# A change to a kernel

A Trainium2 kernel in raw Bass. Each change is traced through the code before it is run; then its result is given, and at the end why.

## The inputs

From the reference program:

~~~python
D_MODEL = 1024
BATCH = 1
SEQ = 1024
DEPTH = 1
N_META = 16
EPS = 1e-6
N_BRANCH = 4
POOL_WINDOWS = (2, 4, 8, 16)
POOL_GROUP = 64
POOL_W = POOL_GROUP * 4
MLA_HEADS = 8
QK_NOPE = 64
QK_ROPE = 32
V_DIM = 64
Q_RANK = 256
KV_RANK = 128
ROPE_THETA = 10000.0
MLA_W = MLA_HEADS * V_DIM
Q_BLOCK = 128
CONF_W = 256
CONF_K = 31
SC_W = 256
SC_K = 3
IN_SPLITS = (POOL_W, POOL_W,
             Q_RANK, KV_RANK, QK_ROPE, MLA_W,
             2 * CONF_W, CONF_W,
             3 * SC_W, SC_W,
             N_BRANCH * D_MODEL)
IN_W = sum(IN_SPLITS)
N_MEM = 256
D_MIX = D_MODEL
ML_HEADS = 4
ML_DH = D_MIX // 2 // ML_HEADS
ML_W = ML_HEADS * ML_DH
ML_CHUNK = 64
CONV_W = 4
FX_HEADS = 8
FX_DH = (D_MIX - ML_W) // FX_HEADS
FX_W = FX_HEADS * FX_DH
X_HEADS = 4
X_DH = D_MODEL // X_HEADS
D_FF = 4 * D_MODEL
IN_SIZES = (2 * ML_W, ML_W, ML_W, ML_HEADS, ML_HEADS, FX_W, FX_W, FX_W, FX_HEADS)
IN_COLS = 4 * ML_W + 2 * ML_HEADS + 3 * FX_W + FX_HEADS
def setup_inputs(seed=0):
    out = dict(first_inputs(seed))
    for name, value in second_inputs(seed + 1).items():
        if name != "x":
            out[name + "_2"] = value
    return out
def setup_inputs(seed=0):
    import zlib
    import numpy as np
    out = dict(_drawn_inputs(seed))
    spreads = {}
    factors = {'gate_bias': 8.0,
     'q_norm_g': 8.0,
     'kv_norm_g': 8.0,
     'conf_dw_b': 4.3,
     'conf_ln_g': 2.965,
     'conf_ln_b': 7.571,
     'ml_conv_b_2': 8.0,
     'ml_b_i_2': 64.0,
     'ml_b_f_2': 42.072,
     'fx_b_f_2': 34.928,
     'ln_x_2': 6.886,
     'ln_mem_2': 4.911}
    for name, (base, spread) in spreads.items():
        noise = np.random.default_rng([zlib.crc32(name.encode()), seed]).standard_normal(out[name].shape)
        drawn = base * np.exp(spread * noise) if base else spread * noise
        out[name] = __import__('jax').numpy.asarray(drawn.astype(out[name].dtype))
    for name, factor in factors.items():
        out[name] = (out[name] * factor).astype(out[name].dtype)
    return out
~~~

## The kernel

This version passes the check below. Parts that the changes do not touch are left out, as marked.

~~~python
from contextlib import ExitStack, contextmanager
import numpy as np
import concourse.bass as bass
from concourse import mybir
F32 = mybir.dt.float32
F32R = mybir.dt.float32r
ALU = mybir.AluOpType
ACT = mybir.ActivationFunctionType
AX = mybir.AxisListType
ds = bass.ds
P = 128
D = 1024
KT = D // P
S = 1024
ST = S // P
META = 16
L = META + S
HB = 512
NEG = -1.0e30
EPS = 1e-6
# ... lines 21 to 43 left out
FIRST = {}
_n = 0
for _name, _it, _w in SEGMENTS:
    FIRST[_name] = _n
# ... lines 48 to 57 left out
GROWS = ("pre", "post", "ln1", "lnx", "lnmem", "ln2", "lnf")
# ... lines 59 to 63 left out
class Steps:
    def __init__(self, order, banks, first):
        self.order, self.first = order, first
        self.keys = [first + (qb + 1) * P for qb in order]
        self.blocks = [qb + 1 + (1 if first else 0) for qb in order]
        self.chunks = [-(-nb // 4) for nb in self.blocks]
        self.cum = [0]
        for st in range(16):
            self.cum.append(self.cum[-1] + self.chunks[st % ST])
        self.per = self.cum[16]
        self.bank = banks
        self.width = [-(-n // HB) for n in self.keys]
# ... lines 76 to 87 left out
TILES = (4, 5, 6, 7, 0, 1, 2, 3)
HALVES = {"w_o": 0, "ml_v": 2, "fx_v": 3, "w_out": 4, "w_xo": 6, "ffn": 8}
class Chain:
    def __init__(self, eng, sem):
        self.eng, self.sem, self.n, self.base = eng, sem, 0, 0
# ... lines 93 to 97 left out
    def loop(self, i, iterations, per):
        n0 = self.n
        self.base, self.n = i * per + n0, 0
        yield
        assert self.n == per, (self.n, per)
        self.base, self.n = 0, n0 + iterations * per
def block_kernel(nc, x_d, meta_d, units_d, vecs_d, grows_d, consts_d, rope_d, poolw_d, mem_d, out_d):
# ... lines 105 to 112 left out
    with ctx:
# ... lines 114 to 117 left out
        A_hi = sb("A_hi", [P, KT, L], F32R)
        A_lo = sb("A_lo", [P, KT, L], F32R)
# ... lines 120 to 125 left out
        pool_w = sb("pool_w", [P, 2, P])
        stat = sb("stat", [P, 96])
# ... lines 128 to 143 left out
        def vec(name, j=0, rows=slice(0, P)):
            c = VEC[name] + j
            return vecs[rows, c:c + 1]
        X = xr("X", 0, [P, ST, D])
        M = xr("M", 0, [P, KT, S])
        mix = xr("mix", 0, [P, KT, S])
# ... lines 150 to 190 left out
        sc_hi = ar("sc_hi", 33024, [P, 2, S], F32R)
        sc_lo = ar("sc_lo", 41216, [P, 2, S], F32R)
# ... lines 193 to 195 left out
        pool_p = ar("pool_p", 16640, [P, 2, S])
        pool_sil = ar("pool_sil", 24832, [P, 2, S])
        pool_hi = ar("pool_hi", 0, [P, 2, S], F32R)
# ... lines 199 to 201 left out
        post_sq = ar("post_sq", 37120, [P, HB])
        ln1_t = norm_temps("ln1", 41216)
# ... lines 204 to 214 left out
        conv = ar("conv", 66752, [P, 2, S])
# ... lines 216 to 227 left out
        x_o = ar("x_o", 38912, [P, KT, S])
        mem_x = ar("mem_x", 74944, [P, 2, D])
        mem_hi = ar("mem_hi", 53376, [P, KT, 256], F32R)
        mem_lo = ar("mem_lo", 61568, [P, KT, 256], F32R)
        mem_t_ = (ar("lnmem_g", 69760, [P, D]), mem_x, ar("lnmem_sq", 61568, [P, D]))
        lnx_t = norm_temps("lnx", 16384)
        ln2_t = norm_temps("ln2", 0)
# ... lines 235 to 239 left out
        ps = ctx.enter_context(nc.psum_tensor("ps", [P, 8, HB], F32))
        def pair(k):
            return ps[:, 2 * k:2 * k + 2, :]
# ... lines 243 to 246 left out
        consts_in, meta_in, late_in, x_in = sem("consts_in"), sem("meta_in"), sem("late_in"), [sem(f"x_in{c}") for c in range(4)]
        in_evac = sem("in_evac")
        in_evac_v = sem("in_evac_v")
        s_norm = {k: sem(f"norm_{k}") for k in ("g", "std", "xn", "tr", "hi", "lo")}
        NORM = {"pre": (0, 0), "ln1": (9, 16), "lnmem": (17, 32), "lnx": (19, 48), "ln2": (27, 64)}
# ... lines 252 to 259 left out
        s_mla, s_fx = asems("mla", ("proj", "projV", "hi")), asems("fx", ())
        cz, cln_f, cln_m, cln_sq, cln_col, cln_std, cln_diag, cln_bc, cln_n, cln_s, cln_f2, cln_hi, cln_lo = (
            sem(f"conf_{k}") for k in ("z", "conv", "mean", "sq", "col", "std", "diag", "bc", "norm", "silu", "prod", "hi", "lo"))
        g_sig, g_mul = sem("gate_sig"), sem("gate_mul")
        GATED = {"mla": 0, "conf": KT, "sc": 2 * KT, "pool": 3 * KT}
        sc_f, sc_h, sc_l = sem("sc_f"), sem("sc_h"), sem("sc_l")
        pl_p, pl_mm, pl_f, pl_h, pl_l = (sem(f"pool_{k}") for k in ("p", "mm", "f", "h", "l"))
        sp_hi, sp_lo = sem("split_hi"), sem("split_lo")
        SPLIT = {"m": 0, "mix": KT, "xo": 2 * KT}
        x_moved = sem("x_moved")
        y_sq, y_cp, y_std, post_g_in, x_new = sem("y_sq"), sem("y_cp"), sem("y_std"), sem("post_g_in"), sem("x_new")
        y_new = sem("y_new")
        sw = {k: sem(f"sweep_{k}") for k in ("ml_v", "fx_v", "w_out", "w_xo", "ffn")}
# ... lines 273 to 278 left out
        xa = {k: sem(f"xa_{k}") for k in ("k", "v", "q", "sc", "nm", "p", "pn", "t", "pt", "vh", "o", "out")}
# ... lines 280 to 283 left out
        def _(sp):
# ... lines 285 to 305 left out
        def _(pool):
            def low(n, slot):
                pool.wait_ge(w_hi_ready, n + 1)
                nc.gpsimd.tensor_tensor(w_lo[:, slot, :], w_raw[:, slot, :], w_hi[:, slot, :].bitcast(F32),
                                        ALU.subtract).then_inc(w_lo_ready, 1)
            def lows(a, b):
                if a % 2:
                    low(a, 1)
                    a += 1
                with pool.Fori(0, (b - a) // 2) as i:
                    low(i * 2 + a, 0)
# ... lines 317 to 323 stand in the diff
                nc.gpsimd.tensor_tensor(X[:, t, :], X[:, t, :], Y[:, t, :], ALU.add).then_inc(x_new, 1)
            lows(split, UNITS)
        @block.tensor
        def _(pe):
            def passes(outs, slot, off, kts, m, hi, lo, step=P, first=True, final=True):
                last = None
                for j, k in enumerate(kts):
                    o = off + j * step
                    for q, (w, v) in enumerate(((w_hi, hi), (w_hi, lo), (w_lo, hi))):
# ... lines 333 to 350 left out
            def norm(name, xn, tiles, pairs=(0, 1), free=None, between=None):
                s, (c0, _) = s_norm, NORM[name]
                for o in range(tiles):
                    if free is not None and o < 2:
                        free(o)
                    pe.wait_ge(s["xn"], c0 + o + 1)
                    if o >= 2:
                        pe.wait_ge(s["lo"], c0 + o - 1)
                    transposes(lambda j: xn[:, o % 2, j * P:(j + 1) * P],
                               lambda j: ps[:, 2 * pairs[o % 2] + j // 4, (j % 4) * P:(j % 4 + 1) * P], KT).then_inc(s["tr"], 1)
                    if between is not None:
                        between(o)
# ... lines 363 to 380 left out
            def sweep_unit(n, slot, kp, hi, lo, off, tiles=TILES, free=None, signal=True, bank=0):
                pe.wait_ge(w_lo_ready, n + 1)
                last = None
                for o, t in enumerate(tiles):
                    if kp == 0 and free is not None:
                        free(o)
                    tok = slice(off + t * P, off + (t + 1) * P)
                    for j in range(2):
                        k = 2 * kp + j
                        for q, (v, w) in enumerate(((hi, w_hi), (hi, w_lo), (lo, w_hi))):
                            last = nc.tensor.matmul(ps[:, bank + t, :], v[:, k, tok], w[:, slot, j * HB:(j + 1) * HB],
                                                    start=(k == 0 and q == 0), stop=(k == KT - 1 and q == 2))
                    if kp == 3 and signal and o + 1 < len(tiles):
                        last.then_inc(bank_done, 1)
                last.then_inc(unit_done, 1)
# ... lines 396 to 440 left out
            def attention(i, s, steps, q, k, v_of, p, pT, rows, head_ready, turn_ready):
                first, per, cum = steps.first, steps.per, steps.cum
                def scores(st):
                    hh, qb, n, _, _ = steps.of(st)
# ... lines 445 to 471 left out
                def values(st):
                    hh, qb, _, nb, _ = steps.of(st)
# ... lines 474 to 501 left out
            with pe.Fori(0, 4) as i:
# ... lines 503 to 535 left out
                passes([(ps[:, 5, :], slice(META, META + HB)), (ps[:, 6, :], slice(META + HB, L))],
                       (n0 + 1) % 2, 0, range(KT), P, A_hi, A_lo).then_inc(unit_done, 1)
                turn_output(i, s, 0, mla_o)
            pe.wait_ge(s_mla["res"], 5)
            n0 = FIRST["conf_in"]
            for u in range(6):
                if u in (2, 3):
                    pe.wait_ge(in_evac, 3 + u - 1)
                if u in (4, 5):
# ... lines 545 to 568 stand in the diff
                    pe.wait_ge(in_evac, 7 + {2: 1, 3: 2, 6: 2, 7: 2}[u])
                if u in (4, 5):
                    pe.wait_ge(in_evac_v, u - 3)
                if u in (6, 7):
                    pe.wait_ge(in_evac_v, u - 3)
                unit(n0 + u, (n0 + u) % 2, u % 2, 4 + u % 2 if u < 4 else None)
                if u == 1:
                    pe.wait_ge(cln_f, 1)
                    for t in range(2):
                        for hb in range(2):
# ... lines 579 to 588 left out
                if u == 5:
                    pe.wait_ge(cln_diag, 1)
                    for hb in range(2):
                        last = nc.tensor.matmul(ps[:, 6 + hb, :], ones, c_diag[:, 4 * hb:4 * hb + 4, :], start=True, stop=True)
# ... lines 593 to 595 left out
                pe.wait_ge(in_evac, 9 + (u + 1))
                unit(n0 + u, (n0 + u) % 2, u % 2, 4 + u % 2 if u < 2 else None)
            pe.wait_ge(in_evac, 9 + 6)
# ... lines 599 to 623 stand in the diff
            n0 = FIRST["ml_v"]
            def rows_read(o):
                if o == 4:
                    pe.wait_ge(r_f, 3)
            for kp in range(4):
                sweep_unit(n0 + kp, (n0 + kp) % 2, kp, A_hi, A_lo, META, free=rows_read)
            pe.wait_ge(sw["ml_v"], 4)
# ... lines 631 to 638 left out
            for u in range(2):
                pe.wait_ge(sw["ml_v"], 6 + 2 * u)
# ... lines 641 to 643 left out
            def ml_head(i):
# ... lines 645 to 653 left out
                for tb in range(2):
                    for sb_ in range(4 * tb + 4):
                        c0 = max(sb_ * P, tb * HB)
# ... lines 657 to 686 left out
            for kp in range(4):
                sweep_unit(n0 + kp, (n0 + kp) % 2, kp, A_hi, A_lo, META, tiles=range(ST),
                           free=lambda o: pe.wait_ge(ml["osig"], 4) if o == 4 else
# ... lines 690 to 710 left out
            c0 = NORM["lnx"][0]
# ... lines 712 to 778 left out
            def ffn_group(i, u0):
# ... lines 780 to 786 left out
                for kp in range(4):
                    pe.wait_ge(ff["lo"], i * 8 + (2 * kp + 3))
                    sweep_unit(n + (8 + kp), (n0 + kp) % 2, kp, U_hi, U_lo, 0,
                               free=lambda o: pe.wait_ge(ff["relu"], i * 8 + 8))
                for kp in range(4):
                    sweep_unit(n + (12 + kp), (n0 + kp) % 2, kp, U_hi, U_lo, 0,
                               free=lambda o: pe.wait_ge(sw["ffn"], i * 16 + (8 + o + 1)))
# ... lines 794 to 797 left out
        def _(act):
            chain = Chain(act, act_chain)
            fn = nc.scalar.activation
            def feed(n, slot, half):
                act.wait_ge(w_landed[slot], (half + 1) * 16)
                fn(w_hi[:, slot, :], w_raw[:, slot, :], ACT.Copy).then_inc(w_hi_ready, 1)
            def settle():
                act.sem_inc(settled, 1)
            def after(n_first, i, per, u):
                n = n_first + u
                if isinstance(i, int):
                    n += i * per
                    if n + 2 < UNITS:
                        act.wait_ge(unit_done, n + 1)
                        feed(n + 2, n % 2, (n + 2) // 2)
                else:
                    act.wait_ge(unit_done, i * per + (n + 1))
                    feed(i * per + (n + 2), n % 2, i * (per // 2) + (n + 2) // 2)
            def bank_ready(half, o, unit):
                if o + 1 < ST:
                    act.wait_ge(bank_done, 7 * half + o + 1)
                else:
# ... lines 820 to 847 stand in the diff
            act.dma_start(consts[:, :, :], consts_d).then_inc(consts_in, 16)
            for c in range(4):
                act.dma_start(X[:, 2 * c:2 * c + 2, :], x_t[:, 2 * c:2 * c + 2, :]).then_inc(x_in[c], 16)
            act.dma_start(pool_w[:, :, :], poolw_d).then_inc(late_in, 16)
            act.dma_start(rope[:, :], rope_d).then_inc(late_in, 16)
# ... lines 853 to 856 left out
            chain(fn(pre_t[2][0:META, :], meta_x[0:META, :], ACT.Square, accum_out=stat[0:META, 16:17]))
            fn(stat[0:META, 17:18], stat[0:META, 16:17], ACT.Sqrt, scale=1.0 / D, bias=vec("eps", rows=slice(0, META)))\
                .then_inc(s_norm["std"], 1)
            for t in range(ST + 1):
                if t < ST:
                    act.wait_ge(x_in[t // 2], 16)
                    chain(fn(pre_t[2][:, :], X[:, t, :], ACT.Square, accum_out=stat[:, t:t + 1]))
                    fn(stat[:, 8 + t:9 + t], stat[:, t:t + 1], ACT.Sqrt, scale=1.0 / D, bias=vec("eps")).then_inc(s_norm["std"], 1)
                act.wait_ge(s_norm["tr"], t + 1)
# ... lines 866 to 895 left out
            def attention(i, s, steps, p, pT, scale):
                first, per, cum = steps.first, steps.per, steps.cum
                def probs(st):
# ... lines 899 to 902 left out
                    fn(p[:, st % 2, 0:n], steps.scores(ps, st), ACT.Exp, bias=stat[:, 64 + st:65 + st], scale=scale,
                       accum_out=stat[:, 80 + st:81 + st]).then_inc(s["p"], 1)
# ... lines 905 to 926 left out
            with act.Fori(0, 4) as i, chain.loop(i, 4, 16 + 2):
# ... lines 928 to 941 left out
                fn(mla_k[0:64, 1, META:L], ps[0:64, 5:7, :], ACT.Copy).then_inc(s["projA"], 1)
# ... lines 943 to 947 left out
                act.wait_ge(s["res"], i + 2)
                settle()
                fn(mla_hi[:, ds(i, 1), :].rearrange("p a c -> p (a c)"), mla_tmp[:, :], ACT.Copy).then_inc(s["hi"], 1)
            n0 = FIRST["conf_in"]
            for u in range(6):
                done(n0, 0, 6, u)
                if u < 2:
                    chain(fn(c_gate[:, u, 0:META], ps[:, 4 + u, 0:META], ACT.Sigmoid))
                    fn(c_gate[:, u, META:L], pair(u), ACT.Sigmoid).then_inc(in_evac, 1)
                if u == 4:
                    act.wait_ge(cz, 2)
# ... lines 959 to 970 stand in the diff
                            act.wait_ge(unit_done, i * 6 + (n0 + u + 1))
                            act.wait_ge(g_mul, i * 4 + (GATED[b] + t + 1))
                            settle()
# ... lines 974 to 980 stand in the diff
                done(n0, 0, 8, u)
                if u < 2:
                    chain(fn(sc_c[:, u, 0:META], ps[:, 4 + u, 0:META], ACT.Copy))
                    fn(sc_c[:, u, META:L], pair(u), ACT.Copy).then_inc(in_evac, 1)
                if u >= 6:
                    fn(sc_sil[:, u - 6, :], pair(u % 2), ACT.Silu).then_inc(in_evac, 1)
                after(n0, 0, 8, u)
                if u == 2:
                    act.wait_ge(cln_n, 2)
                    fn(c_sq[:, :, :], c_acc[:, :, :], ACT.Square).then_inc(cln_sq, 1)
                if u == 4:
                    act.wait_ge(cln_col, 1)
                    fn(stat[:, 32:40], ps[:, 6, 0:8], ACT.Sqrt, scale=1.0 / 256, bias=vec("eps")).then_inc(cln_std, 1)
            for t in range(2):
                act.wait_ge(cln_n, 3 + t)
                fn(c_sq[:, t, :], c_acc[:, t, :], ACT.Silu, scale=vec("conf_ln_g", t), bias=vec("conf_ln_b", t)).then_inc(cln_s, 1)
            for t in range(2):
                act.wait_ge(cln_f2, t + 1)
                fn(conf_hi[:, t, :], c_acc[:, t, :], ACT.Copy).then_inc(cln_hi, 1)
            for t in range(2):
                act.wait_ge(sc_f, t + 1)
                act.wait_ge(cln_lo, 2)
                fn(sc_hi[:, t, :], sc_y[:, t, :], ACT.Copy).then_inc(sc_h, 1)
            act.wait_ge(sc_l, 2)
            n0 = FIRST["pool_in"]
            for t in range(2):
                in_u = n0 + t
                act.wait_ge(unit_done, in_u + 1)
                chain(fn(pv[:, t, 0:META], ps[:, 4 + t, 0:META], ACT.Copy))
                fn(pv[:, t, META:L], pair(t), ACT.Copy).then_inc(in_evac, 1)
                after(n0, 0, 4, t)
            for t in range(2):
                done(n0, 0, 4, 2 + t)
# ... lines 1014 to 1046 stand in the diff
            chain(fn(rows["u"][ML_F_ROW:ML_F_ROW + 4, :], ps[0:4, 0:2, :], ACT.Identity, bias=vec("b_i", rows=slice(0, 4))))
            act.sem_inc(r_f, 1)
            after(n0, 0, 1, 0)
            act.wait_ge(r_f, 3)
            hi64 = slice(64, 128)
            chain(fn(rows["e"][hi64, :], rows["f"][hi64, :], ACT.Abs))
            chain(fn(rows["e"][hi64, :], rows["e"][hi64, :], ACT.Exp, scale=-1.0))
            chain(fn(rows["e"][hi64, :], rows["e"][hi64, :], ACT.Ln, bias=1.0))
            act.sem_inc(r_ln, 1)
            act.wait_ge(s_norm["lo"], NORM_END["ln1"])
            act.dma_start(spill_d, X[:, :, :]).then_inc(x_moved, 16)
# ... lines 1058 to 1069 left out
            fn(em_col[:, :, :], ps[:, 6:8, :].rearrange("p a (b c) -> p (a b) c", c=P)[:, :, ML_F_ROW:ML_F_ROW + 4], ACT.Exp,
               scale=-1.0).then_inc(r_em, 1)
# ... lines 1072 to 1091 left out
            def ml_head(i, last):
# ... lines 1093 to 1095 left out
                for tb in range(2):
                    for sb_ in range(4 * tb + 4):
                        c0 = max(sb_ * P, tb * HB)
# ... lines 1099 to 1102 left out
                        bias = u_col[:, sb_, ds(i, 1)]
# ... lines 1104 to 1120 left out
                fn(stat[:, 8:16], stat[:, 0:8], ACT.Sqrt, scale=1.0 / P, bias=vec("eps")).then_inc(ml["std"], 1)
# ... lines 1122 to 1126 left out
                fn(mix[:, i, :], pair(2), ACT.Sigmoid).then_inc(ml["osig"], 1)
                after(n0, 0, 12, gate)
# ... lines 1129 to 1131 left out
            def fx_values():
                for kp in range(3):
                    after(n0, 0, 4, kp)
                for t in range(ST):
                    bank_ready(HALVES["fx_v"], t, n0 + 3)
                    fn(fx_v[:, t, :], ps[:, t, :], ACT.Identity).then_inc(sw["fx_v"], 1)
# ... lines 1138 to 1144 stand in the diff
                s = s_fx
                for hh in range(2):
                    act.dma_start(fx_q[96:97, hh, :], c_d[ds(i * 2 + hh, 1), :]).then_inc(s["aux"], 16)
                    act.dma_start(fx_k[64:65, hh, :], nc_d[ds(i * 2 + hh, 1), :]).then_inc(s["aux"], 16)
                for u in range(2):
                    act.wait_ge(unit_done, i * 2 + (n0 + u + 1))
                    fn(fx_q[0:64, u, :], ps[0:64, 2 * u:2 * u + 2, :], ACT.Identity).then_inc(s["projA"], 1)
                    fn(fx_k[0:64, u, :], ps[64:128, 2 * u:2 * u + 2, :], ACT.Identity).then_inc(s["projA"], 1)
# ... lines 1153 to 1159 stand in the diff
            for u in range(7):
                after(n0, 0, 8, u)
            act.dma_start(lnx_t[0][:, :], grows_d[GROWS.index("lnx"):GROWS.index("lnx") + 1, :].to_broadcast([P, D]))\
                .then_inc(s_norm["g"], 16)
            for o, t in enumerate(TILES):
                act.wait_ge(sw["w_out"], ST + o + 1)
                chain(fn(lnx_t[2][:, :], X[:, t, :], ACT.Square, accum_out=stat[:, 32 + t:33 + t]))
            fn(stat[:, 40:48], stat[:, 32:40], ACT.Sqrt, scale=1.0 / D, bias=vec("eps")).then_inc(s_norm["std"], 1)
            after(n0, 0, 8, 7)
            c0 = NORM["lnx"][0]
            def lnx_high(i, o, e):
                act.wait_ge(s_norm["tr"], i * 2 + (c0 + o + 1))
                settle()
                fn(A_hi[:, :, ds(i * (2 * P) + (META + o * P), P)],
                   pair((3, 0)[e]).rearrange("p a (b c) -> p (a b) c", c=P), ACT.Copy).then_inc(s_norm["hi"], 1)
            n0 = FIRST["x_k"]
            act.sem_inc(xa["k"], 2)
            act.sem_inc(xa["v"], 1)
# ... lines 1178 to 1197 left out
            with act.Fori(0, 4) as i:
                for u in range(2):
                    act.wait_ge(unit_done, i * 2 + (n0 + u + 1))
                    fn(x_q[:, u, :], pair(2 + u), ACT.Identity).then_inc(xa["q"], 1)
                    after(n0, i, 2, u)
                def xprob(qb):
                    act.wait_ge(xa["nm"], i * 8 + (qb + 1))
                    fn(x_p[:, qb % 4, :], ps[:, qb % 4, 0:256], ACT.Exp, bias=stat[:, 64 + qb:65 + qb], scale=0.0625,
                       accum_out=stat[:, 80 + qb:81 + qb]).then_inc(xa["p"], 1)
                def xcopy(qb):
                    act.wait_ge(xa["t"], i * 8 + (qb + 1))
                    fn(x_pT[:, :, qb * P:(qb + 1) * P], ps[:, 4 + qb % 2, 0:256].rearrange("p (a b) -> p a b", b=P),
                       ACT.Copy).then_inc(xa["pt"], 1)
# ... lines 1211 to 1214 left out
                    if qb + 3 < ST:
                        xprob(qb + 3)
                for dt in range(2):
# ... lines 1218 to 1229 stand in the diff
                for u in range(8):
                    act.wait_ge(unit_done, i * 16 + (n0 + u + 1))
                    if u >= 2:
                        act.wait_ge(ff["sq"], i * 8 + (u - 1))
                    fn(relu[:, u % 2, :], pair(ffn_pair(u)), ACT.Relu).then_inc(ff["relu"], 1)
                    after(n0, i, 16, u)
                    act.wait_ge(ff["sq"], i * 8 + (u + 1))
                    fn(U_hi[:, u, :], relu2[:, :], ACT.Copy).then_inc(ff["hi"], 1)
                for u in range(8, 16):
                    after(n0, i, 16, u)
# ... lines 1240 to 1242 left out
            act.dma_start(lnf_t[0][:, :], grows_d[6:7, :].to_broadcast([P, D])).then_inc(lf_g, 16)
            for o, t in enumerate(TILES):
                act.wait_ge(sw["ffn"], 8 + 56 + o + 1)
                chain(fn(lnf_t[2][:, :], X[:, t, :], ACT.Square, accum_out=stat[:, t:t + 1]))
                fn(stat[:, 8 + t:9 + t], stat[:, t:t + 1], ACT.Sqrt, scale=1.0 / D, bias=vec("eps")).then_inc(lf_std, 1)
        @block.vector
        def _(dve):
            chain = Chain(dve, dve_chain)
            v = nc.vector
            class Norm:
                def __init__(self, name, src, xn_t, dst_hi, dst_lo, order, col, off, pairs=(0, 1)):
                    self.name, self.src, self.t, self.hi, self.lo = name, src, xn_t, dst_hi, dst_lo
                    self.order, self.col, self.off, self.pairs = order, col, off, pairs
                    self.c0, self.g0 = NORM[name]
                    self.next = 0
                def xn(self):
                    o, c = self.next, self.col + 8 + self.next
                    self.next += 1
                    if o == 0:
                        dve.wait_ge(s_norm["g"], self.g0 + 16)
                    dve.wait_ge(s_norm["std"], STD[self.name] + o + 1)
                    chain(v.reciprocal(stat[:, c:c + 1], stat[:, c:c + 1]))
                    if o >= 2:
                        dve.wait_ge(s_norm["tr"], self.c0 + o - 1)
                    v.scalar_tensor_tensor(self.t[1][:, o % 2, :], self.src(self.order[o]), stat[:, c:c + 1], self.t[0][:, :],
                                           ALU.mult, ALU.mult).then_inc(s_norm["xn"], 1)
                def low(self, o):
                    dve.wait_ge(s_norm["hi"], self.c0 + o + 1)
                    cols = slice(self.off + self.order[o] * P, self.off + (self.order[o] + 1) * P)
                    v.tensor_tensor(self.lo[:, :, cols], pair(self.pairs[o % 2]).rearrange("p a (b c) -> p (a b) c", c=P),
                                    self.hi[:, :, cols].bitcast(F32), ALU.subtract).then_inc(s_norm["lo"], 1)
                def run(self):
                    if self.next == 0:
                        self.xn()
                    for o in range(len(self.order)):
                        if self.next < len(self.order) and self.next <= o + 1:
                            self.xn()
                        self.low(o)
            dve.wait_ge(s_norm["g"], 16)
            g, xn, _ = pre_t
# ... lines 1283 to 1364 left out
            dve.sem_inc(s_mla["res"], 1)
# ... lines 1366 to 1377 left out
                v.tensor_tensor(mla_tmp[:, :], pair(0).rearrange("p a b -> p (a b)"), sil_mg[:, :], ALU.mult).then_inc(s["res"], 1)
# ... lines 1379 to 1384 left out
            for t in range(2):
                dve.wait_ge(unit_done, n0 + 3 + t)
                chain(v.tensor_tensor(zc[:, t, 30:30 + META], ps[:, 4 + t, 0:META], c_gate[:, t, 0:META], ALU.mult))
                v.tensor_tensor(zc[:, t, 30 + META:30 + L], pair(t).rearrange("p a b -> p (a b)"), c_gate[:, t, META:L],
                                ALU.mult).then_inc(cz, 1)
            def first_tap(t):
                return v.tensor_scalar(c_acc[:, t, :], zc[:, t, META:META + S], vec("conf_w", 31 * t), vec("conf_b", t),
                                       ALU.mult, ALU.add)
            dve.wait_ge(cz, 2)
            v_taps = 7
            chain(first_tap(0))
            chain(first_tap(1))
            for tap in range(1, v_taps):
# ... lines 1398 to 1411 stand in the diff
                            dve.wait_ge(g_sig, i * 4 + (GATED[b] + t + 3))
                            m_j = M[:, ds(i * 4 + t, 1), :].rearrange("p a c -> p (a c)")
                            prod = pair(2 + e).rearrange("p a b -> p (a b)")
                            if first:
                                v.tensor_tensor(m_j, prod, sigs[e][:, :], ALU.mult).then_inc(g_mul, 1)
                            else:
                                v.tensor_tensor(gtmp[:, :], prod, sigs[e][:, :], ALU.mult).then_inc(g_mul, 1)
                                dve.wait_ge(g_mul, i * 4 + (GATED[b] + t + 3))
                                chain(v.tensor_tensor(m_j, m_j, gtmp[:, :], ALU.add))
                        if kind == "conv":
                            for tap in range(6 * h, 6 * h + 6):
                                for c in range(2):
                                    chain(v.scalar_tensor_tensor(
# ... lines 1425 to 1430 stand in the diff
            for t in range(2):
                dve.wait_ge(cln_m, 1)
                v.scalar_tensor_tensor(c_acc[:, t, :], pair(3).rearrange("p a b -> p (a b)"), -1.0 / 256, c_acc[:, t, :],
                                       ALU.mult, ALU.add).then_inc(cln_n, 1)
            for t in range(2):
# ... lines 1436 to 1438 left out
                v.tensor_tensor(sc_u[:, t, META:L], pair(t).rearrange("p a b -> p (a b)"), sc_c[:, t, META:L],
# ... lines 1440 to 1479 left out
            dve.sem_inc(pl_p, 1)
# ... lines 1481 to 1483 left out
            wadd(win_b, win_a, 4, 7)
            wadd(win_a, win_b, 8, 15, q64)
            chain(v.tensor_copy(win_a[0:64, META:L], win_b[0:64, META:L]))
# ... lines 1487 to 1493 stand in the diff
                v.scalar_tensor_tensor(pool_p[:, t, :], pair(2 + t).rearrange("p a b -> p (a b)"), vec("pool_scale", t),
                                       pool_sil[:, t, :], ALU.mult, ALU.mult).then_inc(pl_f, 1)
# ... lines 1496 to 1532 stand in the diff
            chain(v.memset(rows["one"][:, :], 1.0))
            n0 = FIRST["ml_if"]
            hi64 = slice(64, 128)
            dve.wait_ge(unit_done, n0 + 1)
            dve.sem_inc(r_f, 1)
            chain(v.tensor_scalar(rows["f"][hi64, :], ps[hi64, 0:2, :], vec("b_f", rows=hi64), None, ALU.add))
            dve.sem_inc(r_f, 1)
# ... lines 1540 to 1545 left out
            dve.sem_inc(r_u, 1)
# ... lines 1547 to 1574 left out
            def ml_head(i, next_k):
# ... lines 1576 to 1581 left out
                for tb in range(2):
                    for sb_ in range(4 * tb + 4):
                        c0 = max(sb_ * P, tb * HB)
# ... lines 1585 to 1630 left out
            dve.sem_inc(s_fx["res"], 1)
# ... lines 1632 to 1657 left out
            c0 = NORM["lnx"][0]
# ... lines 1659 to 1688 left out
            ln2 = Norm("ln2", lambda t: X[:, t, :], ln2_t, A_hi, A_lo, TILES, 0, META)
# ... lines 1690 to 1695 left out
            dve.sem_inc(ff["lo"], 1)
# ... lines 1697 to 1700 left out
                    v.tensor_tensor(relu2[:, :], relu[:, u % 2, :], relu[:, u % 2, :], ALU.mult).then_inc(ff["sq"], 1)
                    dve.wait_ge(ff["hi"], i * 8 + (u + 1))
                    v.tensor_tensor(U_lo[:, u, :], relu2[:, :], U_hi[:, u, :].bitcast(F32), ALU.subtract).then_inc(ff["lo"], 1)
# ... lines 1704 to 1722 left out
def _units(i):
# ... lines 1724 to 1745 left out
        for hb in range(2):
            for kp in range(4):
                put(slabs(w, kp, hb * HB))
    off = {}
# ... lines 1750 to 1752 left out
        off[nm] = c
# ... lines 1754 to 1795 left out
    for kp in range(4):
# ... lines 1797 to 1803 left out
    for kp in range(4):
# ... lines 1805 to 1865 left out
def kernel(**inputs):
# ... lines 1867 to 1869 left out
    pool_w = np.zeros((P, 2, P), np.float32)
# ... lines 1871 to 1891 left out
~~~

## The check

Each version is built for the chip and then run in the instruction-level simulator with its race detector on. The run must end, and the outputs must be finite and agree with the reference within bounds. A version can fail by a data race, a semaphore race, a deadlock, NaN or inf, wrong values, a read of memory that it has not written, or a refusal by the build. The simulator fills memory that was never written with NaN and refuses most reads of bytes that still belong to an earlier tile.

## Change 1, to the kernel above

~~~diff
--- before.py
+++ after.py
@@ -317,7 +317,7 @@
                     low(i * 2 + (a + 1), 1)
                 if (b - a) % 2:
                     low(b - 1, 0)
-            split = FIRST["ml_if"] + 2
+            split = FIRST["ml_if"] + 1
             lows(0, split)
             for o, t in enumerate(TILES):
                 pool.wait_ge(y_new, o + 1)
@@ -545,24 +545,34 @@
                     pe.wait_ge(cz, u - 3)
                 unit(n0 + u, (n0 + u) % 2, u % 2, 4 + u % 2 if u < 4 else None)
             pe.wait_ge(in_evac, 3 + 4)
-            def gates(b, kts, hi, lo):
+            def gates(b, kts, hi, lo, after_first=None, before_product=None):
                 n0 = FIRST[f"gates_{b}"]
-                with pe.Fori(0, KT // 4) as i:
+                def four_tiles(i):
                     for h in range(2):
                         for e in range(2):
                             u = 3 * h + e
                             pe.wait_ge(g_sig, i * 4 + (GATED[b] + 2 * h + e + 1))
                             unit(i * 6 + (n0 + u), (n0 + u) % 2, e)
+                            if after_first is not None and i == 0 and u == 0:
+                                after_first()
                         u = 3 * h + 2
                         pe.wait_ge(w_lo_ready, i * 6 + (n0 + u + 1))
+                        if before_product is not None and i == 0 and h == 0:
+                            before_product()
                         for e in range(2):
                             pe.wait_ge(g_mul, i * 4 + (GATED[b] + 2 * h + e + 1))
                             last = passes(halves(2 + e, off=0), (n0 + u) % 2, e * kts * P, range(kts), P, hi, lo)
                         last.then_inc(unit_done, 1)
-                pe.wait_ge(g_sig, GATED[b] + KT + 2)
-                pe.wait_ge(g_mul, GATED[b] + KT + 2)
+                if after_first is None:
+                    with pe.Fori(0, KT // 4) as i:
+                        four_tiles(i)
+                else:
+                    four_tiles(0)
+                    four_tiles(1)
             pe.wait_ge(s_mla["out"], 5)
             gates("mla", 4, mla_hi, mla_lo)
+            pe.wait_ge(g_sig, GATED["mla"] + KT + 2)
+            pe.wait_ge(g_mul, GATED["mla"] + KT + 2)
             n0 = FIRST["sc_in"]
             for u in range(8):
                 if u in (2, 3, 6, 7):
@@ -599,25 +609,32 @@
             pe.wait_ge(cln_lo, 2)
             gates("conf", 2, conf_hi, conf_lo)
             pe.wait_ge(sc_l, 2)
-            gates("sc", 2, sc_hi, sc_lo)
-            pe.wait_ge(late_in, 32)
-            for t in range(2):
-                pe.wait_ge(pl_p, t + 1)
-                for hb in range(2):
-                    last = nc.tensor.matmul(ps[:, 4 + 2 * t + hb, :], pool_w[:, t, :], pool_p[:, t, hb * HB:(hb + 1) * HB],
-                                            start=True, stop=True)
-                last.then_inc(pl_mm, 1)
+            def pool_products():
+                pe.wait_ge(late_in, 32)
+                pe.wait_ge(g_mul, GATED["sc"] + 2)
+                for t in range(2):
+                    pe.wait_ge(pl_p, t + 1)
+                    for hb in range(2):
+                        last = nc.tensor.matmul(ps[:, 4 + 2 * t + hb, :], pool_w[:, t, :], pool_p[:, t, hb * HB:(hb + 1) * HB],
+                                                start=True, stop=True)
+                    last.then_inc(pl_mm, 1)
+            gates("sc", 2, sc_hi, sc_lo, pool_products, lambda: pe.wait_ge(pl_f, 2))
             pe.wait_ge(pl_l, 2)
             gates("pool", 2, pool_hi, pool_lo)
-            def sweep(name, split, hi, lo, off, evac):
+            def sweep(name, split, hi, lo, off, evac, tiles=TILES, free=None):
                 n0 = FIRST[name]
                 for kp in range(4):
                     pe.wait_ge(sp_lo, SPLIT[split] + 2 * kp + 2)
-                    sweep_unit(n0 + kp, (n0 + kp) % 2, kp, hi, lo, off)
+                    sweep_unit(n0 + kp, (n0 + kp) % 2, kp, hi, lo, off, tiles=tiles, free=free)
                 for kp in range(4):
                     sweep_unit(n0 + 4 + kp, (n0 + kp) % 2, kp, hi, lo, off,
-                               free=lambda o: pe.wait_ge(evac, o + 1))
-            sweep("w_o", "m", A_hi, A_lo, META, y_cp)
+                               free=lambda o: pe.wait_ge(evac, tiles.index(TILES[o]) + 1))
+            def gates_read(o):
+                if o == 0:
+                    pe.wait_ge(g_sig, GATED["pool"] + KT + 2)
+                if o == 4:
+                    pe.wait_ge(g_mul, GATED["pool"] + KT + 2)
+            sweep("w_o", "m", A_hi, A_lo, META, y_cp, range(ST), gates_read)
             n0 = FIRST["ml_if"]
             norm("ln1", ln1_t[1], ST, (2, 3), lambda o: pe.wait_ge(y_cp, ST + 2 * o + 2), lead_in(NORM["ln1"][0], n0, 1))
             lead_out("ln1", n0, 1)
@@ -820,28 +837,28 @@
                     act.wait_ge(unit_done, unit + 1)
             def done(n_first, i, per, u):
                 act.wait_ge(unit_done, i * per + (n_first + u + 1))
-            def norm(s, src, xn_t, dst_hi, order, col, off, pairs=(0, 1), ready=None, then=None, ahead=None):
-                g, xn, sq = xn_t
-                j = GROWS.index(s)
-                c0, _ = NORM[s]
-                act.dma_start(g[:, :], grows_d[j:j + 1, :].to_broadcast([P, D])).then_inc(s_norm["g"], 16)
-                def stats(o):
-                    if ready is not None:
-                        ready(o)
-                    chain(fn(sq[:, :], src(order[o]), ACT.Square, accum_out=stat[:, col + o:col + o + 1]))
-                    fn(stat[:, col + 8 + o:col + 9 + o], stat[:, col + o:col + o + 1], ACT.Sqrt, scale=1.0 / D,
-                       bias=vec("eps")).then_inc(s_norm["std"], 1)
-                ahead = ahead or (len(order) if then is not None else 1)
-                for o in range(ahead):
-                    stats(o)
-                if then is not None:
-                    then()
-                for o, t in enumerate(order):
-                    if o + 1 < len(order) and o + 1 >= ahead:
-                        stats(o + 1)
-                    act.wait_ge(s_norm["tr"], c0 + o + 1)
-                    fn(dst_hi[:, :, off + t * P:off + (t + 1) * P], pair(pairs[o % 2]).rearrange("p a (b c) -> p (a b) c", c=P),
-                       ACT.Copy).then_inc(s_norm["hi"], 1)
+            class Norm:
+                def __init__(self, name, src, xn_t, dst_hi, order, col, off, pairs=(0, 1), ready=None):
+                    self.name, self.src, self.t, self.hi, self.order = name, src, xn_t, dst_hi, order
+                    self.col, self.off, self.pairs, self.ready, self.next = col, off, pairs, ready, 0
+                    j = GROWS.index(name)
+                    act.dma_start(xn_t[0][:, :], grows_d[j:j + 1, :].to_broadcast([P, D])).then_inc(s_norm["g"], 16)
+                def stats(self):
+                    o, c = self.next, self.col + self.next
+                    self.next += 1
+                    if self.ready is not None:
+                        self.ready(o)
+                    chain(fn(self.t[2][:, :], self.src(self.order[o]), ACT.Square, accum_out=stat[:, c:c + 1]))
+                    fn(stat[:, c + 8:c + 9], stat[:, c:c + 1], ACT.Sqrt, scale=1.0 / D, bias=vec("eps")).then_inc(s_norm["std"], 1)
+                def run(self):
+                    if self.next == 0:
+                        self.stats()
+                    for o, t in enumerate(self.order):
+                        if self.next < len(self.order) and self.next <= o + 1:
+                            self.stats()
+                        act.wait_ge(s_norm["tr"], NORM[self.name][0] + o + 1)
+                        fn(self.hi[:, :, self.off + t * P:self.off + (t + 1) * P],
+                           pair(self.pairs[o % 2]).rearrange("p a (b c) -> p (a b) c", c=P), ACT.Copy).then_inc(s_norm["hi"], 1)
             act.dma_start(meta_x[0:META, :], meta_d).then_inc(meta_in, 16)
             act.dma_start(vecs[:, :], vecs_d).then_inc(consts_in, 16)
             act.dma_start(pre_t[0][:, :], grows_d[0:1, :].to_broadcast([P, D])).then_inc(s_norm["g"], 16)
@@ -959,12 +976,12 @@
                 if u >= 4:
                     fn(sil_cg[:, u - 4, :], pair(u % 2), ACT.Silu).then_inc(in_evac, 1)
                 after(n0, 0, 6, u)
-            def gates(b, branch):
+            def gates(b, branch, after_first=None, before_last=None):
                 n0 = FIRST[f"gates_{b}"]
                 if b == "mla":
                     act.sem_inc(g_sig, 2)
                 sigs = (sig, sig_mla if b == "mla" else sig_b)
-                with act.Fori(0, KT // 4) as i:
+                def four_tiles(i):
                     for h in range(2):
                         for e in range(2):
                             u, t = 3 * h + e, 2 * h + e
@@ -974,7 +991,17 @@
                             fn(sigs[e][:, :], pair(e), ACT.Sigmoid, bias=vecs[:, ds(i * 4 + (VEC["gate_bias"] + 8 * branch + t), 1)])\
                                 .then_inc(g_sig, 1)
                             after(n0, i, 6, u)
+                            if after_first is not None and i == 0 and u == 0:
+                                after_first()
+                        if before_last is not None and i == 1 and h == 1:
+                            before_last()
                         after(n0, i, 6, 3 * h + 2)
+                if after_first is None and before_last is None:
+                    with act.Fori(0, KT // 4) as i:
+                        four_tiles(i)
+                else:
+                    four_tiles(0)
+                    four_tiles(1)
             gates("mla", 1)
             n0 = FIRST["sc_in"]
             for u in range(8):
@@ -1014,33 +1041,43 @@
                 fn(pool_sil[:, t, :], pair(t), ACT.Silu).then_inc(in_evac, 1)
                 after(n0, 0, 4, 2 + t)
             gates("conf", 2)
-            gates("sc", 3)
-            for t in range(2):
-                act.wait_ge(pl_f, t + 1)
-                fn(pool_hi[:, t, :], pool_p[:, t, :], ACT.Copy).then_inc(pl_h, 1)
-            gates("pool", 0)
-            def split_hi(key, src, ready):
-                for k in range(KT):
+            def pool_high():
+                for t in range(2):
+                    act.wait_ge(pl_f, t + 1)
+                    fn(pool_hi[:, t, :], pool_p[:, t, :], ACT.Copy).then_inc(pl_h, 1)
+            gates("sc", 3, after_first=pool_high)
+            def split_hi(src, ready, tiles=range(KT)):
+                for k in tiles:
                     ready(k)
                     fn(A_hi[:, k, META:L], src[:, k, :], ACT.Copy).then_inc(sp_hi, 1)
-            act.wait_ge(g_mul, 4 * KT + 3)
-            split_hi("m", M, lambda k: None)
+            def m_ready(k):
+                act.wait_ge(g_mul, GATED["pool"] + 8 if k < 5 else 4 * KT + 3)
+            gates("pool", 0, before_last=lambda: split_hi(M, m_ready, range(2)))
+            split_hi(M, m_ready, range(2, KT))
             act.wait_ge(sp_lo, SPLIT["m"] + KT)
             act.dma_start(X[:, :, :], x_t).then_inc(x_moved, 16)
             act.dma_start(post_g[:, :], grows_d[1:2, :].to_broadcast([P, D])).then_inc(post_g_in, 16)
             n0 = FIRST["w_o"]
-            for hb in range(2):
+            ln1 = None
+            for hb, tiles in enumerate((range(ST), TILES)):
                 for kp in range(3):
                     after(n0, 0, 8, 4 * hb + kp)
-                for o, t in enumerate(TILES):
+                if hb:
+                    act.wait_ge(y_sq, 1)
+                    ln1 = Norm("ln1", lambda t: X[:, t, :], ln1_t, A_hi, TILES, 32, META, (2, 3),
+                               ready=lambda o: act.wait_ge(x_new, o + 1))
+                for o, t in enumerate(tiles):
                     bank_ready(HALVES["w_o"] + hb, o, n0 + 4 * hb + 3)
-                    chain(fn(post_sq[:, :], ps[:, t, :], ACT.Square, accum_out=stat[:, 8 * hb + t:8 * hb + t + 1]))
+                    c = 8 * hb + t
+                    chain(fn(post_sq[:, :], ps[:, t, :], ACT.Square, accum_out=stat[:, c:c + 1]))
                     fn(Y[:, t, hb * HB:(hb + 1) * HB], ps[:, t, :], ACT.Identity).then_inc(y_cp, 1)
+                    if hb:
+                        fn(stat[:, 24 + t:25 + t], stat[:, c:c + 1], ACT.Sqrt, scale=1.0 / D, bias=stat[:, 16 + t:17 + t])\
+                            .then_inc(y_std, 1)
+                        if o >= 5:
+                            ln1.stats()
                 after(n0, 0, 8, 4 * hb + 3)
-            act.wait_ge(y_sq, 1)
-            fn(stat[:, 24:32], stat[:, 16:24], ACT.Sqrt, scale=1.0 / D, bias=vec("eps")).then_inc(y_std, 1)
-            norm("ln1", lambda t: X[:, t, :], ln1_t, A_hi, TILES, 32, META, (2, 3),
-                 ready=lambda o: act.wait_ge(x_new, o + 1))
+            ln1.run()
             n0 = FIRST["ml_if"]
             done(n0, 0, 1, 0)
             act.wait_ge(r_f, 1)
@@ -1138,7 +1175,11 @@
                 after(n0, 0, 4, 3)
             act.wait_ge(ml["out"], 5)
             act.wait_ge(mem_in, 16)
-            norm("lnmem", lambda t: mem_x[:, t, :], mem_t_, mem_hi, range(2), 0, 0, (2, 3), then=fx_values)
+            lnmem = Norm("lnmem", lambda t: mem_x[:, t, :], mem_t_, mem_hi, range(2), 0, 0, (2, 3))
+            lnmem.stats()
+            lnmem.stats()
+            fx_values()
+            lnmem.run()
             act.wait_ge(s_fx["out"], 1)
             n0 = FIRST["fx_heads"]
             with act.Fori(0, 4) as i, chain.loop(i, 4, 0):
@@ -1153,7 +1194,7 @@
                     after(n0, i, 2, u)
                 attention(i, s, FX_STEPS, fx_p, fx_pT, 0.125)
                 act.wait_ge(s["pv"], i * 16 + 16)
-            split_hi("mix", mix, lambda k: act.wait_ge(s_fx["res"], max(2, k - 2)))
+            split_hi(mix, lambda k: act.wait_ge(s_fx["res"], max(2, k - 2)))
             act.wait_ge(sp_lo, SPLIT["mix"] + KT)
             act.dma_start(X[:, :, :], spill_d).then_inc(x_moved, 16)
             n0 = FIRST["w_out"]
@@ -1218,12 +1259,16 @@
                     act.wait_ge(xa["o"], i * 2 + (dt + 1))
                     settle()
                     fn(x_o[:, ds(i * 2 + dt, 1), :].rearrange("p a c -> p (a c)"), pair((3, 0)[dt]), ACT.Identity).then_inc(xa["out"], 1)
-            split_hi("xo", x_o, lambda k: act.wait_ge(xa["out"], 2 + k + 1))
+            split_hi(x_o, lambda k: act.wait_ge(xa["out"], 2 + k + 1))
             n0 = FIRST["w_xo"]
             for u in range(7):
                 after(n0, 0, 8, u)
-            norm("ln2", lambda t: X[:, t, :], ln2_t, A_hi, TILES, 0, META, (0, 1),
-                 ready=lambda o: act.wait_ge(sw["w_xo"], ST + o + 1), then=lambda: after(n0, 0, 8, 7), ahead=6)
+            ln2 = Norm("ln2", lambda t: X[:, t, :], ln2_t, A_hi, TILES, 0, META, (0, 1),
+                       ready=lambda o: act.wait_ge(sw["w_xo"], ST + o + 1))
+            for o in range(6):
+                ln2.stats()
+            after(n0, 0, 8, 7)
+            ln2.run()
             act.wait_ge(s_norm["lo"], NORM_END["ln2"])
             n0 = FIRST["ffn"]
             def ffn_group(i):
@@ -1398,14 +1443,15 @@
                 for t in range(2):
                     chain(v.scalar_tensor_tensor(c_acc[:, t, :], zc[:, t, META + tap:META + tap + S], vec("conf_w", 31 * t + tap),
                                                  c_acc[:, t, :], ALU.mult, ALU.add))
-            def gates(b, first, kind):
+            def gates(b, first, kind, before_last=None):
                 n0 = FIRST[f"gates_{b}"]
                 if first:
                     dve.sem_inc(g_mul, 2)
                 sigs = (sig, sig_mla if b == "mla" else sig_b)
-                per = {"conv": 24, "add": 4}[kind]
-                with dve.Fori(0, KT // 4) as i, chain.loop(i, KT // 4, per):
+                def four_tiles(i):
                     for h in range(2):
+                        if before_last is not None and i == 1 and h == 1:
+                            before_last()
                         dve.wait_ge(unit_done, i * 6 + (n0 + 3 * h + 3))
                         for e in range(2):
                             t = 2 * h + e
@@ -1425,6 +1471,12 @@
                                         c_acc[:, c, :], zc[:, c, ds(i * 12 + (META + v_taps + tap), S)],
                                         vecs[:, ds(i * 12 + (VEC["conf_w"] + 31 * c + v_taps + tap), 1)],
                                         c_acc[:, c, :], ALU.mult, ALU.add))
+                if before_last is None:
+                    with dve.Fori(0, KT // 4) as i, chain.loop(i, KT // 4, {"conv": 24, "add": 4}[kind]):
+                        four_tiles(i)
+                else:
+                    four_tiles(0)
+                    four_tiles(1)
             gates("mla", True, "conv")
             dve.sem_inc(cln_f, 1)
             n0 = FIRST["sc_in"]
@@ -1487,7 +1539,6 @@
             chain(pool_mean(1))
             dve.sem_inc(pl_p, 1)
             gates("conf", False, "add")
-            gates("sc", False, "add")
             for t in range(2):
                 dve.wait_ge(pl_mm, t + 1)
                 dve.wait_ge(in_evac, 14 + t)
@@ -1496,37 +1547,41 @@
             for t in range(2):
                 dve.wait_ge(pl_h, t + 1)
                 v.tensor_tensor(pool_lo[:, t, :], pool_p[:, t, :], pool_hi[:, t, :].bitcast(F32), ALU.subtract).then_inc(pl_l, 1)
-            gates("pool", False, "add")
-            dve.sem_inc(g_mul, 1)
+            gates("sc", False, "add")
             def split_lo_tile(key, src, k):
                 dve.wait_ge(sp_hi, SPLIT[key] + k + 1)
                 v.tensor_tensor(A_lo[:, k, META:L], src[:, k, :], A_hi[:, k, META:L].bitcast(F32), ALU.subtract)\
                     .then_inc(sp_lo, 1)
-            def split_lo(key, src):
-                for k in range(KT):
+            gates("pool", False, "add", before_last=lambda: (split_lo_tile("m", M, 0), split_lo_tile("m", M, 1)))
+            dve.sem_inc(g_mul, 1)
+            def split_lo(key, src, tiles=range(KT)):
+                for k in tiles:
                     split_lo_tile(key, src, k)
-            split_lo("m", M)
-            dve.wait_ge(y_cp, 2 * ST)
-            chain(v.tensor_tensor(stat[:, 16:24], stat[:, 0:8], stat[:, 8:16], ALU.add))
+            split_lo("m", M, range(2, KT))
+            dve.wait_ge(y_cp, ST)
+            chain(v.tensor_scalar(stat[:, 16:24], stat[:, 0:8], 1.0 / D, EPS, ALU.mult, ALU.add))
             dve.sem_inc(y_sq, 1)
-            dve.wait_ge(y_std, 1)
-            chain(v.reciprocal(stat[:, 24:32], stat[:, 24:32]))
             dve.wait_ge(post_g_in, 16)
             dve.wait_ge(x_moved, 16)
             ln1 = Norm("ln1", lambda t: X[:, t, :], ln1_t, A_hi, A_lo, TILES, 32, META, (2, 3))
             def new_y(o):
                 t = TILES[o]
+                dve.wait_ge(y_cp, ST + o + 1)
+                dve.wait_ge(y_std, o + 1)
+                chain(v.reciprocal(stat[:, 24 + t:25 + t], stat[:, 24 + t:25 + t]))
                 v.scalar_tensor_tensor(Y[:, t, :], Y[:, t, :], stat[:, 24 + t:25 + t], post_g[:, :], ALU.mult, ALU.mult)\
                     .then_inc(y_new, 1)
-            for o in range(3):
+            for o in range(7):
                 new_y(o)
-            for o in range(ST):
-                ln1.xn()
-                if o + 3 < ST:
-                    new_y(o + 3)
-                if o >= 1:
-                    ln1.low(o - 1)
-            ln1.low(ST - 1)
+                if o in (5, 6):
+                    ln1.xn()
+            ln1.low(0)
+            new_y(7)
+            ln1.xn()
+            for o in range(1, ST):
+                ln1.low(o)
+                if o + 2 < ST:
+                    ln1.xn()
             dve.wait_ge(s_norm["lo"], NORM_END["ln1"])
             for nm in ("u", "m", "b", "f"):
                 chain(v.memset(rows[nm][:, :], 0.0))
~~~

### Trace

**Step 1. Hunks in order.**
- Pool: `split` goes from ml_if+2 to ml_if+1 (w_lo slots, x_new).
- PE `gates`: gains `after_first` and `before_product`, is unrolled when hooked, and keeps its closing g_sig/g_mul waits only after mla.
- PE: the pool products move into gates("sc"), after unit 0 (banks 4-7, pl_mm, pl_f). `sweep` gains tiles and free, and w_o half 0 runs range(ST).
- ACT: `norm` becomes class `Norm`. `gates` gains hooks. `pool_high` moves into gates("sc"), and split_hi of M tiles 0-1 moves into gates("pool").
- ACT w_o: tile orders, y_std per tile, ln1.stats inside the loop at o>=5.
- ACT: lnmem, ln2 and the mix/xo splits are respelled.
- DVE: `gates` gains a hook, the pool scaling moves before gates("sc"), split_lo of tiles 0-1 moves early, and the y statistics and ln1 order change.

**Step 2. Pool split.** Does ml_if still get its low part before the adds? `lows(0, ml_if+1)` ends with `low(ml_if)`. Its w_hi comes from `after(n0, 0, 8, 6)`, which feeds w_o+8 = ml_if and stands before the hb=1 tile loop. The low of ml_if+1 is fed by `after(..., 7)`, after that loop. The loop now waits on x_new, so the old split would have closed a cycle; the new one does not. For odd a, `low(a, 1)` keeps slot parity; for even a the loop starts at slot 0.

**Step 3. PE gates without closing waits.** g_sig and g_mul start at 2 and gain 8 per branch, so they are 18 after conf. In sc, unit 0 waits g_sig 17, so the read of pair 0 is over; unit 1 waits 18 for pair 1. Products wait g_mul 17 and 18. The pool gates wait 25 and up in the same way. `i == 0` is evaluated only when a hook is present, and then i is an int. The two trips call `unit(i*6 + ...)`, and 6 is even, so slots hold.

**Step 4. Pool products.** Banks 4-7 held conf products, and `pe.wait_ge(g_mul, GATED["sc"] + 2)` is 18, meaning all were read. DVE after gates("conf") waits pl_mm, writes pool_p and raises pl_f. ACT `pool_high` runs after sc unit 0 and its feed of unit 2, so PE units 1 and 2 have weights. PE then waits pl_f 2 before the sc products overwrite banks 4-7. DVE waits pl_h and makes pool_lo, then enters gates("sc"). No circular wait: PE's pool products need nothing from ACT after unit 0, because pl_p was raised before.

**Step 5. pool_hi written earlier.** Its bytes are 0-8192, while sc_hi and sc_lo occupy 33024-49408 and pool_p/pool_sil 16640-33024. conf_hi's address is left out, but pl_f follows g_mul 18, hence the end of every conf product read. sigs and gtmp were already live beside pool_hi in gates("pool"). pool_lo's line is left out.

**Step 6. Early split of M.** Can ACT overwrite A_hi while gate units still read it? In pool i=1, h=1, `before_last` follows both e sigmoids, which waited unit_done for units 9 and 10, the last readers of A. The product unit reads pool_hi/pool_lo. M readiness: g_mul 32 means six pool products (tiles 0-5), so the chained adds of tiles 0-4 lie before it; `k < 5` matches. Tiles 5-7 wait 35, raised after the gates. Chain's body is left out; its use as same-engine ordering is taken from its calls.

DVE waits sp_hi 1 and 2 before its h=1 products. ACT needs g_mul 32, raised at the end of h=0, and units 9 and 10. For those PE needs g_sig and their weights, which ACT feeds ahead of `before_last`. No cycle. A_lo follows sp_hi, so it is also after units 9 and 10.

**Step 7. w_o first half.** PE visits tiles 0..7. At o=0 it waits g_sig 34 (2+32), freeing banks 0-3; at o=4 g_mul 34 frees 4-7. kp=0 needs sp_lo 2, k=0,1 only. ACT enumerates range(ST), so bank_done 1..7 name the same banks. In half 1, o=0 is bank 4: `tiles.index(4)+1` = 5 = its y_cp. o=4 is bank 0, y_cp 1. For other sweeps this gives o+1 as before.

**Step 8. Y statistics.** DVE waits y_cp 8, then forms ss0/D+EPS in stat 16-23 and raises y_sq. ACT waits y_sq before half 1 and computes sqrt(ss1/D + stat[16+t]); the value equals the old one. The Square is chained before the Sqrt reads c. new_y(o) waits y_std o+1, and `reciprocal` touches only column 24+t. EPS is module-level. X load and post_g are waited on first.

**Step 9. ln1 interlock.** ACT o=5: y_std 6, stats(0) waits x_new 1; Pool gets y_new 1 from new_y(0), which needs y_std 1. DVE new_y(5) then xn(0) (std 1); new_y(6), xn(1) (std 2). ACT o=7: stats(2), x_new 3, then `after(7)`. low(0) needs hi 1, hence tr 1, hence xn 1. new_y(7) needs y_std 8, already issued. xn(2) has std 3 and tr 1. Middle: ACT run o=2 does stats(3) before tr 3; DVE after low(1) takes xn(3), std 4. Last: low(5) then xn(7), whose stats(7) come at ACT o=6 before tr 7; low(6) and low(7) close. x_new 8 follows y_new 8, so Pool reaches ml_v's lows.

**Step 10. Banks before all y_cp.** DVE once waited y_cp 16 before any xn; now xn(0) may come at 14. Transposes use banks 4,5 (PE waits y_cp 18-16... corrected: ST+2 = 10) and 6,7 (12). The ml_if lead-in is left out; its results are read from `ps[..., 0:2]`, and banks 0,1 are the fifth and sixth TILES, y_cp 14, which xn(0) follows through new_y(5). Banks 2,3 wait until ml_v, after xn(7), hence y_cp 16. Same-bank ACT/PE collision, which the Trainium skill's page "PSUM — Partial Sum Buffer" calls an error, is thus excluded.

**Step 11. Early ln1 buffers.** ln1_t starts at 41216, where post_sq ends at 39168. The old bytes include sc_lo; PE's sc reads ended before unit_done values ACT saw. The gain DMA is still counted to g0+16. DVE's xn follows ACT's std, which follows x_new, so X is whole. A_hi is rewritten only after `after(..., 7)`, that is after w_o's last read.

**Step 12. Respelled norms.** lnmem: two stats, fx_values, run. ln2: six stats, then stats(6) at o=5. Both equal the old order. The split keys were unused in split_hi.

**Step 13. Weighing.** No fault follows. The riskiest new access is the ml_if lead-in into banks 0,1 while ACT still evacuates w_o, closed by `dve.wait_ge(y_cp, ST + o + 1)` at o=5 ahead of `ln1.xn()`. The residual risk is in unprinted lines (lead_in, pool_lo, post_g and Y addresses). Forecast: it should pass.

Verdict before the run: it passes the check (chance of passing: 84 in 100).

### Result

The version passed the check.

## Why change 1 passed

A near version deadlocked:

~~~text
DeadlockException: Deadlock detected!
simulate(): machine quiescent with 36 timeline(s) still parked — deadlock:
  core 0 I-11007: parked on SemWait { wait: SyncWait { sync_type: semaphore, id: 189, ant_name: Some("x_new"), wait_mode: sem_ge_imm, wait_value: Some(1), wait_reg: None }, receive_overhead_ns: 8 }
  core 0 I-13716: parked on SemWait { wait: SyncWait { sync_type: semaphore, id: 118, ant_name: Some("norm_std"), wait_mode: sem_ge_imm, wait_value: Some(10), wait_reg: None }, receive_overhead_ns: 7 }
[cut]
~~~

From that version to this one:

~~~diff
--- before.py
+++ after.py
@@ -318,5 +318,5 @@
                 if (b - a) % 2:
                     low(b - 1, 0)
-            split = FIRST["ml_if"] + 2
+            split = FIRST["ml_if"] + 1
             lows(0, split)
             for o, t in enumerate(TILES):
~~~

The easiest break was a cycle through `x_new`. The ACT half-1 loop of w_o now calls `ln1.stats()` at `o >= 5`, and its first call waits for `x_new` 1. Pool raises `x_new` only after `lows(0, split)`. `after(n0, 0, 8, 7)` feeds unit n0 + 9, which is ml_if + 1, and stands behind that ACT loop.

In the near version `split = FIRST["ml_if"] + 2`, so Pool must first do `low(ml_if + 1)` and waits for that feed. ACT waits for Pool and Pool for ACT. The message shows `x_new` waiting for 1, likely ACT in `stats(0)`. It also shows `norm_std` waiting for 10, likely DVE in `ln1.xn()`, whose Sqrt ACT never reaches. The Pool wait is not in the printed part.

With `split = FIRST["ml_if"] + 1`, the last low before the adds is that of ml_if. Its high part comes from `after(n0, 0, 8, 6)`, ahead of the loop. DVE raises `y_new` 1 through `new_y(0)`, which waits for `y_cp` 9 and `y_std` 1, so Pool can add and ACT goes on.

The deciding rule is from the code: each engine's program waits in its written order, and a feed behind a wait cannot serve what that wait needs. The message confirms it. A chip run of either version: not run.

The trace in hindsight. Step 2 decided it, naming the cycle that the near version ran into; step 9 followed the same interlock to its last trip. Step 13 ranked the `ml_if` lead-in into banks 0 and 1 as the riskiest access; the near run shows that the `split` line was at least as critical.

Steps 5, 10 and 11 rested in part on left-out lines: the addresses of `conf_hi`, `pool_lo`, `post_g` and `Y`, the body of `lead_in`, and what else lay under `ln1_t`. Step 6 took the ordering of `Chain` from its calls. The pass settles for this simulator run that none of these raced or gave wrong values; it settles nothing about the chip.

To carry over. When a wait is moved ahead of a weight feed on one engine, check that the engine raising the awaited semaphore does not first need that feed; compare the last unit index it handles with the last one fed before the wait.
